# A change to a kernel

A Trainium2 kernel in Tile for eight cores. Each change is traced through the code before it is run; then its result is given, and at the end why.

## The inputs

From the reference program:

~~~python
D_MODEL = 1024
BATCH = 1
SEQ = 256
DEPTH = 1
DEC_BATCH = 1
DEC_SEQ = 256
PAST_LEN = 128
GRID_W = 64
NA_HEADS = 8
NA_HEAD_DIM = 64
NA_WIDTH = NA_HEADS * NA_HEAD_DIM
NA_ROWS = 8
NA_COLS = 16
NA_KEY_COLS = 2 * NA_COLS
SG_WIDTH = 512
SG_GROUPS = 4
SG_GROUP_DIM = SG_WIDTH // SG_GROUPS
SG_CHUNK = 128
CV_WIDTH = 512
CV_KERNEL = 31
IN_WIDTH = 3 * NA_WIDTH + 2 * SG_WIDTH + 2 * CV_WIDTH
SPLIT_POINTS = (NA_WIDTH, 2 * NA_WIDTH, 3 * NA_WIDTH, 3 * NA_WIDTH + SG_WIDTH,
                3 * NA_WIDTH + 2 * SG_WIDTH, 3 * NA_WIDTH + 2 * SG_WIDTH + CV_WIDTH)
N_BRANCH = 3
N_EXPERTS = 16
N_GROUPS = 4
EXPERTS_PER_GROUP = N_EXPERTS // N_GROUPS
TOP_K = 2
EXPERT_FF = 512
ALPHA = (2 * DEPTH) ** 0.25
BETA = (8 * DEPTH) ** -0.25
LN_EPS = 1e-5
NEG_INF = -1e30
kernel_name = "hybrid_na_sgmlp_conv_moe_encoder"
~~~

The reference program's inputs, by name, type and shape, before any split over the cores:

~~~text
x_prompt: bfloat16 [1, 256, 1024]
x_sample: bfloat16 [1, 256, 1024]
emb_ln_g: bfloat16 [1024]
emb_ln_b: bfloat16 [1024]
w_in: bfloat16 [1, 1024, 3584]
b_in: bfloat16 [1, 3584]
w_gate: bfloat16 [1, 1024, 3072]
b_gate: bfloat16 [1, 3072]
rpb: bfloat16 [1, 8, 15, 31]
w_a_o: bfloat16 [1, 512, 1024]
sg_ln_g: bfloat16 [1, 512]
sg_ln_b: bfloat16 [1, 512]
w_s: bfloat16 [1, 4, 128, 128]
b_s: bfloat16 [1, 4, 128]
w_b_o: bfloat16 [1, 512, 1024]
conv_w: bfloat16 [1, 31, 512]
conv_b: bfloat16 [1, 512]
cv_ln_g: bfloat16 [1, 512]
cv_ln_b: bfloat16 [1, 512]
w_c_o: bfloat16 [1, 512, 1024]
w_o: bfloat16 [1, 1024, 1024]
b_o: bfloat16 [1, 1024]
ln1_g: bfloat16 [1, 1024]
ln1_b: bfloat16 [1, 1024]
w_router: bfloat16 [1024, 16]
b_router: bfloat16 [16]
w_e1: bfloat16 [1, 16, 1024, 512]
w_e3: bfloat16 [1, 16, 1024, 512]
w_e2: bfloat16 [1, 16, 512, 1024]
ln2_g: bfloat16 [1, 1024]
ln2_b: bfloat16 [1, 1024]
~~~

## The kernel

This version passes the check below. Parts that the changes do not touch are left out, as marked.

~~~python
import numpy as np
import ml_dtypes
import concourse.bass as bass
import concourse.tile as tile
from concourse import mybir
from concourse.libnrt import (
    PhysicalAddress,
    get_dma_mask_from_physical,
    logical_to_physical_core_id,
)
from concourse.kernels.custom_comms.operand import DstId, remote_transfer
BF = mybir.dt.bfloat16
F32 = mybir.dt.float32
F16 = mybir.dt.float16
U32 = mybir.dt.uint32
ACT = mybir.ActivationFunctionType
ALU = mybir.AluOpType
AX = mybir.AxisListType
ENG = mybir.EngineType
ALPHA = 2.0 ** 0.25
EPS = 1e-5
NEG = -1e30
# ... lines 23 to 60 left out
def mask_of(engines):
    return sum(1 << e for e in engines)
def kernel(tc, ins, outs):
    nc = tc.nc
    pe, dve, act, pool, sp = nc.tensor, nc.vector, nc.scalar, nc.gpsimd, nc.sync
    def w(name):
        return ins[name]
# ... lines 68 to 93 left out
    ):
        _n = [0]
        def t(shape, dt=BF, name=None, tag=""):
            _n[0] += 1
            return sb.tile(shape, dt, name=f"{name or 't'}_{_n[0]}", tag=tag)
        def ps(shape, dt=F32, pl=None):
            _n[0] += 1
            return (pl or psA).tile(shape, dt, name=f"ps_{_n[0]}", tag="ps")
        SR = t([128, 8, 8], F32, "SR")
# ... lines 103 to 120 left out
        ) as cc:
            s_t, s_c, s_a, s_m, s_m1, s_x, s_g, s_y0, s_y1, s_f0, s_f1, s_x2, s_y2, s_n, s_z, s_h0, s_h1 = cc.sems
            with tc.manual_schedule():
                CB = t([128, 768], BF, "CB")
                CFb = t([128, 194], BF, "CFb")
                CF = t([128, 194], F32, "CF")
# ... lines 127 to 139 left out
                W = {n: t([128, 8, 128], BF, "W" + n, "W" + n) for n in ("q", "k", "v", "u", "s", "a", "g")}
                Wgt = [t([128, 8, 256], BF, f"Wgt{b}", f"Wgt{b}") for b in range(3)]
                RE = t([16, 128], BF, "RE")
                RA = t([39, 128], BF, "RA")
                RB = t([11, 128], BF, "RB")
                RC = t([16, 128], BF, "RC")
                ROWS = t([14, 512], BF, "ROWS")
# ... lines 147 to 150 left out
                WO = big[:].rearrange("p (k f) -> p k f", k=8)
# ... lines 152 to 156 left out
                def row(name, width=128):
                    a = w(name)
                    a = a[0] if len(a.shape) == 2 else a[:]
                    return a.rearrange("(k p) -> k p", p=width)
                def load_wo(k, n):
                    sp.dma_start(
                        out=WO[:, k : k + n, :],
                        in_=w("w_o")[0, 128 * k : 128 * (k + n), :].rearrange("(k p) f -> p k f", p=128),
                    )
                names = ("emb_ln_g", "emb_ln_b", "b_o", "ln1_g", "ln1_b", "ln2_g", "ln2_b")
                col = {"q": 0, "k": 512, "v": 1024, "u": 1536, "s": 2048, "a": 2560, "g": 3072}
                def load_row(n):
                    j = names.index(n)
                    sp.dma_start(out=ROWS[2 * j : 2 * j + 2, :], in_=row(n, 512))
                def load_x(m):
                    sp.dma_start(out=Wx[m][:], in_=w(f"w_{m}_o")[0].rearrange("(s p) f -> p s f", p=128))
                for arm in tc.SwitchCoreId([ENG.SP], n=128):
# ... lines 174 to 176 left out
                    def load_w(n):
                        c0 = col[n] + 128 * i
                        sp.dma_start(
                            out=W[n][:],
                            in_=w("w_in")[0, :, c0 : c0 + 128].rearrange("(k p) f -> p k f", p=128),
                        )
                    def load_t7(h):
                        base = w("rpb")[0, h, 4:11, :]
                        sp.dma_start(
                            out=T7[64 * h : 64 * h + 64, :, :],
                            in_=bass.AP(
                                tensor=base.tensor, offset=base.offset - 48, ap=[[1, 64], [31, 7], [1, 64]]
                            ),
                        )
                    def load_bgate(br):
                        c0 = br * 1024 + 256 * i
                        sp.dma_start(
                            out=RB[2 * br : 2 * br + 2, :],
                            in_=w("b_gate")[0, c0 : c0 + 256].rearrange("(m p) -> m p", p=128),
                        )
                    def load_rb(r_, n):
                        sp.dma_start(out=RB[r_ : r_ + 1, :], in_=w(n)[0] if n == "b_s" else w(n)[:, :])
                    def load_wgt(br):
                        c0 = br * 1024 + 256 * i
                        sp.dma_start(
                            out=Wgt[br][:],
                            in_=w("w_gate")[0, :, c0 : c0 + 256].rearrange("(k p) f -> p k f", p=128),
                        )
                    def load_xo(h):
                        sp.dma_start(
                            out=xo[h * 64 : h * 64 + 64, :],
                            in_=xb[0, 64 * i : 64 * i + 64, h * 512 : h * 512 + 512],
                        )
# ... lines 210 to 245 left out
                    load_row("emb_ln_b")
                def load_e(tiles, name, e, ks=slice(None)):
                    sp.dma_start(
                        out=tiles[e][:, ks], in_=w(name)[0, e].rearrange("(k p) f -> p k f", p=128)[:, ks]
                    )
                def hold(dst, src, eng=pool):
                    eng.tensor_copy(dst, src)
                mhalf = t([128, 4], F32, "mhalf")
                hp = t([128, 286], F16, "hp")
                wz = t([128, 128], BF, "wz")
                dve.memset(wz[:], 0.0)
                pool.memset(mhalf[:], -0.5)
                none8 = t([64, 8], F32, "none8")
                pool.memset(none8[:], -1.0)
                pool.memset(hp[:], 0.0)
                mkb = t([64, 9, 2], BF, "mkb")
                pool.memset(mkb[:], 0.0)
                pool.memset(onf[:], 1.0)
                epsc = t([128, 2], F32, "epsc")
                pool.memset(epsc[:, 0:1], 0.0)
                pool.memset(epsc[:, 1:2], EPS * 512.0)
                def rstd_of(var_ap, n):
                    ve = t([128, n], F32, "ve")
                    dve.tensor_scalar(ve[:], var_ap, EPS, None, op0=ALU.add)
                    r = t([128, n], F32, "rstd")
                    pool.tensor_tensor(r[:], ve[:], mhalf[:, 0:n], op=ALU.pow)
                    return r
                def pick(lo, n, rows):
                    return ident[0:rows, lo : lo + 1].broadcast_to([rows, n])
                def warm(n, wide=False):
                    pw = ps([128, 512])
                    for _ in range(n):
                        if wide:
                            pe.matmul(pw[:], lhsT=wz[:], rhs=CB[:, 0:512], start=True, stop=True)
                        else:
                            pe.matmul(pw[:, 0:128], lhsT=wz[:], rhs=wz[:], start=True, stop=True)
                def proj(n):
                    o = ps([128, 256])
                    for j, k in enumerate((0, 1, 5, 2, 6, 3, 7, 4)):
                        pe.matmul(o[:], lhsT=W[n][:, k, :], rhs=xT[:, k, :], start=(j == 0), stop=(j == 7))
                    return o
# ... lines 287 to 304 left out
                def arrived(dst, sem, inc=16):
                    cc.wait_inc(sem, inc, acquire=[dst])
                def pair_sum(pq, part, j, n):
                    pe.matmul(pq[:], lhsT=pairavg, rhs=part, start=(j == 0), stop=(j == n - 1))
                def rstd_pair(pq):
                    m = t([128, 1], F32)
                    dve.tensor_copy(m[:], pq[:, 0:1])
                    ve = t([128, 1], F32)
                    dve.scalar_tensor_tensor(
                        ve[:], m[:], m[:], pq[:, 1:2], op0=ALU.mult, op1=ALU.subtract, reverse1=True
                    )
                    r = t([128, 1], F32)
                    pool.tensor_tensor(r[:], ve[:], mhalf[:, 0:1], op=ALU.pow)
                    return m, r
                def sum_sq(src, dst):
                    junk = t([128, 512], BF, "junk", "xg_")
                    act.activation(junk[:, 0 : src.shape[-1]], src, ACT.Square, accum_out=dst)
                hv = {}
                def spread(n, scale=1.0, pool_=None):
                    j = names.index(n)
                    ph = ps([128, 512], F32, pool_ or psB)
                    for h in range(2):
                        pe.matmul(
                            ph[64 * h : 64 * h + 64, :], lhsT=pick(2 * j + h, 64, 14), rhs=ROWS[:],
                            start=True, stop=True,
                        )
                    hv[n] = t([128, 512], F32, n, f"hv{j % 5}")
                    act.activation(hv[n][:], ph[:], ACT.Copy, scale=scale)
                warm(48)
                ident16 = t([128, 128], F16, "ident16")
# ... lines 335 to 344 left out
                def x_stats(T, h):
                    dve.bn_stats(st0[T][:, h, :], xin[T][:, h * 512 : h * 512 + 512])
                def x_rstd(T):
                    dve.bn_aggr(mv0[T][:], st0[T][:])
                    return rstd_of(mv0[T][:, 1:2], 1)
                def x_norm(T, r):
                    dve.tensor_scalar(
                        xh[T][:], xin[T][:], mv0[T][:, 0:1], r[:], op0=ALU.subtract, op1=ALU.mult
                    )
# ... lines 354 to 356 left out
                def x_transpose(T):
                    ts = slice(T * 128, T * 128 + 128)
                    for k in (4, 5, 6, 7, 0, 1, 2, 3) if T == 0 else (0, 1, 2, 3, 5, 6, 7, 4):
                        if k < 4:
                            dst = tpA[:, k, ts]
                        elif T == 0:
                            dst = tpB[0][:, k - 4, :]
                        else:
                            dst = tpD[:] if k == 4 else tpB[1][:, k - 5, :]
                        pe.transpose(dst, xh[T][:, k * 128 : k * 128 + 128], ident16[:])
                def x_drain_act(T):
                    for k in range(4 + T, 8):
                        act.activation(
                            xT[:, k, T * 128 : T * 128 + 128], tpB[T][:, k - 4 - T, :], ACT.Identity,
                            bias=embb[:, k : k + 1], scale=embg[:, k : k + 1],
                        )
                def x_drain_dve():
                    for k in range(5):
                        dve.tensor_scalar(
                            xT[:, k, :] if k < 4 else xT[:, k, 128:256], tpA[:, k, :] if k < 4 else tpD[:],
                            embg[:, k : k + 1], embb[:, k : k + 1], op0=ALU.mult, op1=ALU.add,
                        )
# ... lines 379 to 388 left out
                PA = t([128, 39], F32, "PA")
# ... lines 390 to 395 left out
                x_drain_dve()
                pool.tensor_copy(idf[:], ident)
                cw = PA[:, 0:31]
                bcf = PA[:, 31:38]
                bq8 = t([128, 1], F32, "bq8")
                bg2 = t([128, 1], F32, "bg2")
                pool.tensor_scalar(bg2[:], bcf[:, 6:7], 0.5, None, op0=ALU.mult)
                pool.tensor_scalar(bq8[:], bcf[:, 0:1], 0.125, None, op0=ALU.mult)
                NP = 21
                dg = yrt[:, 0 : NP * 128].rearrange("p (k c) -> p k c", c=128)
                for k in range(NP):
                    if k % 3 == 2:
                        pool.tensor_scalar(dg[:, k, :], ident, cw[:, k : k + 1], None, op0=ALU.mult)
                    elif k % 4 == 0:
                        act.mul(dg[:, k, :], ident, cw[:, k : k + 1])
                    else:
                        dve.tensor_scalar(dg[:, k, :], ident, cw[:, k : k + 1], None, op0=ALU.mult)
                pool.tensor_tensor(
                    T7[:], T7[:], maskn.unsqueeze(1).broadcast_to([128, 7, 64]), op=ALU.add
                )
# ... lines 416 to 438 left out
                ST = t([128, 4, 2], F32, "ST")
                def own_stats(j, src):
                    st = t([128, 6], F32)
                    dve.bn_stats(st[:], src)
                    return lambda: dve.bn_aggr(ST[:, j, :], st[:])
# ... lines 444 to 507 left out
                def gate_part(br, m):
                    pz = ps([128, 256])
                    def part(lo, hi):
                        for k in range(lo, hi):
                            pe.matmul(
                                pz[:], lhsT=Wgt[br][:, k, m * 128 : m * 128 + 128], rhs=xT[:, k, :],
                                start=(k == 0), stop=(k == 7),
                            )
                    j = br * 2 + m
                    def drain():
                        act.activation(tg[:, br, m, :], pz[:], ACT.Tanh, bias=PH[:, j : j + 1], scale=0.5)
                    return part, drain
                def gate_mm(br, m):
                    part, drain = gate_part(br, m)
                    part(0, 8)
                    return drain
# ... lines 524 to 526 left out
                PB = t([128, 11], F32, "PB")
# ... lines 528 to 535 left out
                def scores(T):
                    both = [(slice(h * 64, h * 64 + 64), ps([128, 256])) for h in range(2)]
                    for rr in range(2):
                        r0 = 3 - 2 * T - rr
# ... lines 540 to 551 left out
                P_ = {}
                rsum = t([128, 4], F32, "rsum")
                def soft(T, h):
                    s_ = scs[T, h]
                    nm = t([128, 1], F32)
                    dve.tensor_reduce(nm[:], s_[:], axis=AX.X, op=ALU.max, negate=True)
                    Pe = t([128, 256], F16)
                    j = TH.index((T, h))
                    act.activation(
                        Pe[:], s_[:], ACT.Exp, bias=nm[:], scale=1.0, accum_out=rsum[:, j : j + 1]
                    )
                    P_[T, h] = Pe
                TH = [(0, 0), (0, 1), (1, 0), (1, 1)]
                for T in range(2):
                    scores(T)
                PH = t([128, 8], F32, "PH")
                pool.tensor_scalar(PH[:], PB[:, 0:8], 0.5, None, op0=ALU.mult)
                g20()
                own = (dve.partition_id() // 4) * 32
# ... lines 571 to 588 left out
                RR = t([128, 128], F32, "RR")
# ... lines 590 to 631 left out
                def normalise(h):
                    dve.reciprocal(rinv[:, 2 * h : 2 * h + 2], rsum[:, 2 * h : 2 * h + 2])
                    for j in (2 * h, 2 * h + 1):
                        Pb[TH[j]] = t([128, 256], F16)
                        dve.tensor_scalar(Pb[TH[j]][:], P_[TH[j]][:], rinv[:, j : j + 1], None, op0=ALU.mult)
# ... lines 637 to 655 left out
                load_row("ln2_g")
                load_row("ln2_b")
                PTs = []
                for T in range(2):
# ... lines 660 to 665 left out
                    PT = t([128, 2, 2, 128], F16)
# ... lines 667 to 678 left out
                for T in range(2):
                    for kt in range(2):
                        for h in range(2):
                            hs = slice(h * 64, h * 64 + 64)
                            pe.matmul(
                                po[hs, T * 128 : T * 128 + 128], lhsT=vsb[:, kt, hs], rhs=PTs[T][:, h, kt, :],
# ... lines 685 to 715 left out
                for n, m in (("c", 0), ("b", 0), ("c", 1), ("a", 0), ("b", 1), ("a", 1)):
# ... lines 717 to 728 left out
                    elif br == 1:
                        ob_ = o
                        if m == 0:
                            pool.tensor_tensor(acc[m][:], o[:], acc[m][:], op=ALU.add)
                    else:
                        if m == 1:
# ... lines 735 to 752 left out
                PC = t([128, 16], F32, "PC")
# ... lines 754 to 759 left out
                hold(E3w[0][0:1, 0, 0:1], mgs[1][0:1, 0, 0:1])
                load_e(E3w, "w_e3", 0, slice(0, 4))
                wrg = t([128, 8, 16], F32, "wrg")
                wrb = t([128, 8, 16], F32, "wrb")
                pool.tensor_tensor(
                    wrg[:], wr[:], PC[:, 0:8].unsqueeze(2).broadcast_to([128, 8, 16]), op=ALU.mult
                )
                pool.tensor_tensor(
                    wrb[:], wr[:], PC[:, 8:16].unsqueeze(2).broadcast_to([128, 8, 16]), op=ALU.mult
                )
                xg_ = t([128, 512], F32, "xg_", "xg_")
                dve.scalar_tensor_tensor(
                    xg_[:], xo[:], mo[:], hv["emb_ln_g"][:], op0=ALU.subtract, op1=ALU.mult
                )
                xnA = t([128, 512], F32, "xn", "xn")
                dve.scalar_tensor_tensor(xnA[:], xg_[:], ro[:], hv["emb_ln_b"][:], op0=ALU.mult, op1=ALU.add)
                pys = [ps([128, 256]) for _ in range(2)]
                for n in range(2):
# ... lines 778 to 785 left out
                pq1 = psB.tile([128, 2], F32, name="pq1", tag="ps")
                y1T = t([128, 4, 128], F32, "y1T", "Wv")
                for m, n in ((0, 0), (0, 1), (1, 0), (1, 1)):
                    if (m, n) == (1, 0):
                        pair_sum(pq1, epsc[:], 0, 3)
                    ns = slice(n * 256, n * 256 + 256)
                    py = pys[n]
                    for k in range(4):
# ... lines 794 to 805 left out
                pl = psA.tile([64, 16], F32, name="plog", tag="ps")
                def logits(n):
                    for c in ((0,), (1, 2, 3))[n]:
                        for h in range(2):
                            pe.matmul(
                                pl[:], lhsT=y1T[:, c, h * 64 : h * 64 + 64], rhs=wrg[:, h * 4 + c, :],
                                start=(c == 0 and h == 0), stop=(c == 3 and h == 1),
                            )
                def turn(n):
                    ptr = ps([128, 2, 128])
                    for c in range(2):
                        pe.transpose(ptr[:, c, :], y1[:, (2 * n + c) * 128 : (2 * n + c) * 128 + 128], identf)
                    (act.copy if n else dve.tensor_copy)(y1T[:, 2 * n : 2 * n + 2, :], ptr[:])
# ... lines 819 to 833 left out
                def send_x(n):
                    yc = t([128, 256], F16, f"yc{n}")
                    dve.tensor_scalar(
                        yc[:], y1[:, n * 256 : n * 256 + 256], m1, r1[:], op0=ALU.subtract, op1=ALU.mult
                    )
                    sem = (s_x, s_x2)[n]
                    inc = cc.remote_dma_broadcast_einops(xa[n], yc[:], remote_sem=sem, repeat="R p f -> S p R f")
                    return xa[n], sem, inc
# ... lines 842 to 888 left out
                hold(E3w[0][0:1, 4, 0:1], gate[0:1, 0, 0:1])
                load_e(E3w, "w_e3", 0, slice(4, 8))
                hold(E1w[1][0:1, 0, 0:1], gate[0:1, 0, 0:1])
                load_e(E1w, "w_e1", 1)
# ... lines 893 to 909 left out
                for R in range(8):
                    for e in range(2):
                        eng = pool if e and R in (3, 5, 7) else dve
                        eng.tensor_scalar(
                            Pm[:, R, e, :], iota1, qs[:, R, e : e + 1], None, op0=ALU.is_equal
                        )
# ... lines 916 to 918 left out
                gtb = t([64, 8, 2], F16, "gtb")
                pool.tensor_tensor(rden[:], gt[:, :, 2], none8[:], op=ALU.pow)
                pool.tensor_tensor(
                    gtb[:], gt[:, :, 0:2], rden[:].unsqueeze(2).broadcast_to([64, 8, 2]), op=ALU.mult
                )
                dgt = t([64, 2, 8, 64], F16, "dgt")
                for e in range(2):
                    pool.tensor_tensor(
                        dgt[:, e],
                        ident16[0:64, 0:64].unsqueeze(1).broadcast_to([64, 8, 64]),
# ... lines 929 to 933 left out
                xg = t([128, 8, 256], F16, "xg", "Wgt2")
                for cs in ((0, 1), (2,), (3,)):
                    pgs = {(c, h): ps([128, 256]) for c in cs for h in range(2)}
                    for R in range(8):
                        for c in cs:
                            for h in range(2):
                                hs = slice(h * 64, h * 64 + 64)
                                lo = c % 2 * 128
                                pe.matmul(
# ... lines 943 to 945 left out
                                )
                    for c in cs:
                        dve.tensor_scalar(
                            xg[:, c, :], pgs[c, 0][:], PC[:, c : c + 1], PC[:, 8 + c : 9 + c],
# ... lines 950 to 956 left out
                def transpose_slots(e):
                    ptp = ps([128, 512], F32, psB)
                    for R in range(8):
                        pe.matmul(
                            ptp[:, R * 64 : R * 64 + 64], lhsT=Pm[0:64, R, e, :], rhs=dgt[:, e, R, :],
                            start=True, stop=True,
                        )
                    dve.tensor_scalar(PTm[:, e, :], ptp[:], 0.5, None, op0=ALU.mult)
                cx = t([128, 4], F32, "cx")
                cadj = t([128, 2], F32, "cadj")
                sp_ = t([128, 2], F32, "sp_")
                dve.tensor_tensor(cx[:, 0:1], cnt[:, 0:1], cnt[:, 1:2], op=ALU.add)
                dve.tensor_scalar(cx[:, 1:2], cx[:, 0:1], 256.0, None, op0=ALU.is_gt)
                dve.tensor_scalar(cx[:, 2:4], cnt[:], cx[:, 1:2], None, op0=ALU.mult)
                dve.tensor_tensor(sp_[:, 0:2], cnt[:], cx[:, 2:4], op=ALU.subtract)
                dve.scalar_tensor_tensor(cadj[:], cnt[:], 128.0, cx[:, 2:4], op0=ALU.min, op1=ALU.max)
                dve.tensor_scalar(cx[:, 0:2], sp_[:], -128.0, 0.0, op0=ALU.add, op1=ALU.max)
                spi = t([128, 1], mybir.dt.int32, "spi")
                dve.tensor_tensor(spi[:], cx[:, 0:1], cx[:, 1:2], op=ALU.subtract)
                cti = t([128, 2], mybir.dt.int32, "cti")
                dve.tensor_copy(cti[:], cadj[:])
                inc = cc.remote_dma_broadcast_einops(cn[:], cadj[:], remote_sem=s_n, repeat="R p f -> S p R f")
                cc.wait_inc(s_n, inc, acquire=[cn[:]])
                Yt = t([128, 2, 2, 512], BF, "Yt", "Wgt1")
                hTs = []
                for e in range(2):
                    p1 = ps([128, 4, 128])
                    p3 = ps([128, 4, 128])
                    ks = (0, 4, 1, 5, 2, 6, 3, 7)
                    def hidden(wt, pt_, m, js):
                        for j in js:
                            pe.matmul(
                                pt_[:, m, :], lhsT=wt[:, ks[j], m * 128 : m * 128 + 128],
                                rhs=xg[:, ks[j], e * 128 : e * 128 + 128], start=(j == 0), stop=(j == 7),
                            )
                    for js in (range(6), range(6, 8)):
                        hidden(E1w[e], p1, 0, js)
                        hidden(E3w[e], p3, 0, js)
                    for m in range(1, 4):
                        hidden(E1w[e], p1, m, range(8))
                    transpose_slots(e)
                    for m in range(1, 4):
                        hidden(E3w[e], p3, m, range(8))
                    th = t([128, 4, 128], F32, "th", f"xin{e}")
                    act.activation(th[:], p1[:], ACT.Tanh, scale=0.5)
                    sl = t([128, 4, 128], F32, "sl", f"xh{e}")
                    dve.scalar_tensor_tensor(sl[:], th[:], 1.0, p1[:], op0=ALU.add, op1=ALU.mult)
                    hT = t([128, 4, 128], BF, "hT", f"hT{e}")
                    dve.tensor_tensor(hT[:], sl[:], p3[:], op=ALU.mult)
                    hTs.append(hT)
                    if e == 0:
                        z1 = t([128, 512], F32, "z1", "Wk")
                        dve.scalar_tensor_tensor(z1[:], y1[:], m1, hv["ln1_g"][:], op0=ALU.subtract, op1=ALU.mult)
                        x1 = t([128, 512], F32, "x1", "Wu")
                        dve.scalar_tensor_tensor(x1[:], z1[:], r1[:], hv["ln1_b"][:], op0=ALU.mult, op1=ALU.add)
                dum2 = t([128, 1], F32, "dum2")
                act.activation(dum2[:], onf[:, 0:1], ACT.Sqrt)
                pieces = ((0, 256), (256, 128), (384, 128))
                def second(n, e):
                    lo, wd = pieces[n]
                    pY = ps([128, 2, wd])
                    for m in range(4):
                        pe.matmul(
                            pY[:], lhsT=hTs[e][:, m, :],
                            rhs=E2w[e][:, m, :].rearrange("p (h f) -> p h f", h=2)[:, :, lo : lo + wd],
                            start=(m == 0), stop=(m == 3),
                        )
                    if e == 0:
                        dve.tensor_copy(Yt[:, e, :, lo : lo + wd], pY[:])
                    else:
                        act.copy(Yt[:, e, :, lo : lo + wd], pY[:])
                def combine(n):
                    lo, wd = pieces[n]
                    yp = t([128, 8, wd], BF, f"yp{n}", ("Wgt0", "Wxc", "Wxb")[n])
                    q = 512 // wd
                    for j, S in enumerate(range(0, 8, q)):
                        pm = ps([128, q, wd])
                        for s in range(q):
                            for e in range(2):
                                for h in range(2):
                                    pe.matmul(
                                        pm[64 * h : 64 * h + 64, s, :],
                                        lhsT=PTm[:, e, (S + s) * 64 : (S + s) * 64 + 64],
                                        rhs=Yt[:, e, h, lo : lo + wd], start=(e == 0), stop=(e == 1),
                                    )
                        if j % 2 == 0:
                            dve.tensor_copy(yp[:, S : S + q, :], pm[:])
                        else:
                            act.copy(yp[:, S : S + q, :], pm[:])
                    sem = (s_y0, s_y1, s_y2)[n]
                    inc = cc.remote_dma_broadcast_einops(
                        yr[n], yp[:], remote_sem=sem, rearrange="R p S f -> S p R f"
                    )
                    return yr[n], sem, inc
                y2 = t([128, 512], F32, "y2", "Ws")
                sts = t([128, 2, 3], F32, "sts")
                pq2 = psB.tile([128, 1], F32, name="pq2", tag="ps")
                def collect(n):
                    lo, wd = pieces[n]
                    cs = slice(lo, lo + wd)
                    py2 = ps([128, wd])
                    for R in range(8):
                        pe.matmul(py2[:], lhsT=ident, rhs=yr[n][:, R, :], start=(R == 0), stop=(R == 7))
                    dve.scalar_tensor_tensor(
                        y2[:, cs], py2[:], 1.0, x1[:, cs], op0=ALU.mult, op1=ALU.add, accum_out=sts[:, 0, n : n + 1]
                    )
                    sum_sq(y2[:, cs], sts[:, 1, n : n + 1])
                def slots_to_rows(Pj, e):
                    ptp = ps([128, 512], F32, psB)
                    for R in range(8):
                        pe.matmul(
                            ptp[:, R * 64 : R * 64 + 64], lhsT=Pj[0:64, R, :], rhs=dgt[:, e, R, :],
                            start=True, stop=True,
                        )
                    return ptp
                def chunk(e, a, b, drain):
                    qj = t([128, 8], F32, "qj")
                    dve.tensor_scalar(qj[:], qs[:, :, e], a, b, op0=ALU.mult, op1=ALU.add)
                    Pj = t([128, 8, 128], F16, "Pj", "xT")
                    for R in range(8):
                        dve.tensor_scalar(Pj[:, R, :], iota1, qj[:, R : R + 1], None, op0=ALU.is_equal)
                    pg = [ps([128, 512]) for _ in range(2)]
                    for R in range(8):
                        for h in range(2):
                            hs = slice(h * 64, h * 64 + 64)
                            pe.matmul(
                                pg[h][:], lhsT=Pj[hs, R, :], rhs=xat[hs, :, R, :], start=(R == 0), stop=(R == 7)
                            )
                    ptp = slots_to_rows(Pj, e)
                    xs = t([128, 2, 512], F16, "xs", "Wxc")
                    dve.tensor_copy(xs[:, 0], pg[0][:])
                    act.copy(xs[:, 1], pg[1][:])
                    xj = t([128, 8, 128], F16, "xj", "Wgt2")
                    for h in range(2):
                        pt = ps([128, 4, 128], F16)
                        for c in range(4):
                            pe.transpose(pt[:, c, :], xs[:, h, c * 128 : c * 128 + 128], ident16[:])
                        for c in range(4):
                            d = c + 4 * h
                            if h == 0:
                                dve.tensor_scalar(
                                    xj[:, d, :], pt[:, c, :], PC[:, d : d + 1], PC[:, 8 + d : 9 + d],
                                    op0=ALU.mult, op1=ALU.add,
                                )
                            else:
                                act.activation(
                                    xj[:, d, :], pt[:, c, :], ACT.Identity, bias=PC[:, 8 + d : 9 + d],
                                    scale=PC[:, d : d + 1],
                                )
                    drain(ptp)
                    p1, p3 = ps([128, 512]), ps([128, 512])
                    for wt, pt_ in ((E1w[e], p1), (E3w[e], p3)):
                        for k in range(8):
                            pe.matmul(pt_[:], lhsT=xj[:, k, :], rhs=wt[:, k, :], start=(k == 0), stop=(k == 7))
                    th = t([128, 512], F32, "th", "xin0")
                    act.activation(th[:], p1[:], ACT.Tanh, scale=0.5)
                    sl = t([128, 512], F32, "sl", "xh0")
                    dve.scalar_tensor_tensor(sl[:], th[:], 1.0, p1[:], op0=ALU.add, op1=ALU.mult)
                    hs_ = t([128, 512], BF, "hs", "hT0")
                    dve.tensor_tensor(hs_[:], sl[:], p3[:], op=ALU.mult)
                    pth = ps([128, 4, 128], BF)
                    for m in range(4):
                        pe.transpose(pth[:, m, :], hs_[:, m * 128 : m * 128 + 128], ident)
                    hj = t([128, 4, 128], BF, "hj", "hT1")
                    act.copy(hj[:], pth[:])
                    return hj
                def spill(e):
                    d = 1 - e
                    mk = t([128, 2], F32, "mk")
                    dve.tensor_scalar(mk[:, 0:1], pcol, sp_[:, e : e + 1], 256.0, op0=ALU.add, op1=ALU.is_gt)
                    dve.tensor_scalar(mk[:, 1:2], mk[:, 0:1], -1.0, 1.0, op0=ALU.mult, op1=ALU.add)
                    def add_rows(ptp):
                        dve.scalar_tensor_tensor(PTm[:, d, :], ptp[:], 0.5, PTm[:, d, :], op0=ALU.mult, op1=ALU.add)
                    hj = chunk(e, -1.0, 257.0, add_rows)
                    Yj = t([128, 2, 512], F32, "Yj", "Wgt0")
                    for h in range(2):
                        pY = ps([128, 512])
                        for m in range(4):
                            pe.matmul(
                                pY[:], lhsT=hj[:, m, :], rhs=E2w[e][:, m, h * 512 : h * 512 + 512],
                                start=(m == 0), stop=(m == 3),
                            )
                        act.activation(Yj[:, h, :], pY[:], ACT.Copy, scale=mk[:, 0:1])
                        dve.scalar_tensor_tensor(
                            Yt[:, d, h, :], Yt[:, d, h, :], mk[:, 1:2], Yj[:, h, :], op0=ALU.mult, op1=ALU.add
                        )
                    act.activation(mk[:, 0:1], mk[:, 0:1], ACT.Sqrt)
                for n, e in ((0, 0), (0, 1), (1, 0), (2, 0), (1, 1), (2, 1)):
                    second(n, e)
                spr = nc.values_load(
                    spi[0:1, 0:1], engines=[ENG.PE, ENG.DVE, ENG.Activation], min_val=-128, max_val=128
                )
                with tc.If(spr != 0):
                    with tc.If(spr > 0):
                        spill(0)
                    with tc.If(spr < 0):
                        spill(1)
                sent = []
                for n in range(3):
                    sent.append(combine(n))
                    if n == 1:
                        cni = t([128, 1], mybir.dt.int32, "cni")
                        dve.tensor_reduce(cni[:], cn[:].rearrange("p r e -> p (r e)"), axis=AX.X, op=ALU.max)
                for a in sent:
                    arrived(*a)
                warm(8)
                def norm2(y, pq, pm, tz, to):
                    z = t([128, 512], F32, "z2", tz)
                    ob = t([128, 512], BF, "ob", to)
                    m = t([128, 1], F32)
                    dve.tensor_reduce(m[:], pm[:], axis=AX.X, op=ALU.add)
                    m2 = t([128, 1], F32)
                    pool.tensor_scalar(m2[:], m[:], m[:], -1.0, op0=ALU.mult, op1=ALU.mult)
                    sd = t([128, 1], F32)
                    act.activation(sd[:], pq[:], ACT.Sqrt, bias=m2[:])
                    dve.scalar_tensor_tensor(
                        z[:], y[:], m[:], hv["ln2_g"][:], op0=ALU.subtract, op1=ALU.mult
                    )
                    rs = t([128, 1], F32)
                    dve.reciprocal(rs[:], sd[:])
                    dve.scalar_tensor_tensor(ob[:], z[:], rs[:], hv["ln2_b"][:], op0=ALU.mult, op1=ALU.add)
                    return ob
                pair_sum(pq2, epsc[:, 1:2], 0, 4)
                for n in range(3):
                    collect(n)
                pm2 = psA.tile([128, 3], F32, name="pm2", tag="ps")
                pair_sum(pq2, sts[:, 1, 0:1], 1, 4)
                pair_sum(pm2, sts[:, 0, :], 0, 1)
                for n in range(1, 3):
                    pair_sum(pq2, sts[:, 1, n : n + 1], n + 1, 4)
                ob = norm2(y2, pq2, pm2, "Wa", "ob")
                def send_out(ob, dst, sems):
                    for arm in tc.SwitchCoreId([ENG.Pool], n=128):
                        me = arm.logical % 8
                        if me == 0:
                            for h, sem in enumerate(sems):
                                cc.wait_inc(sem, 56, acquire=[dst[64 * h : 64 * h + 64]])
                            continue
                        ((pa, en),) = routes(arm, [0], 8)
                        for h, sem in enumerate(sems):
                            hs = slice(64 * h, 64 * h + 64)
                            cc.remote_dma_fused(
                                [
                                    remote_transfer(
                                        dst_ids=[DstId(rid=pa.rid, pnc=pa.pnc)],
                                        dma_engine_mask=mask_of(en),
                                        remote_sem=sem.sem,
                                        src=ob[hs, :],
                                        dst=dst[hs, me, :],
                                    )
                                ]
                            )
                def store_out(ob, src, eng, kind):
                    for arm in tc.SwitchCoreId([kind], n=128):
                        if arm.logical % 8 == 0:
                            for h in range(2):
                                eng.dma_start(
                                    out=outs[0][0, 0:64, h * 512 : h * 512 + 512], in_=ob[h * 64 : h * 64 + 64, :]
                                )
                            for h in range(2):
                                for b in range(2):
                                    r0 = 1 - b
                                    eng.dma_start(
                                        out=outs[b][0, 64 * r0 : 256, h * 512 : h * 512 + 512].rearrange(
                                            "(r p) f -> p r f", p=64
                                        ),
                                        in_=src[h * 64 : h * 64 + 64, 4 * b + r0 : 4 * b + 4, :],
                                    )
                send_out(ob, fin, (s_f0, s_f1))
                for d in (SR, Fcs, Fa, *mgr, cn, gt):
                    sp.keepalive_nop([sp.lower_ap(d[0:1, 0, :])])
                for d in (*xa, *yr):
                    sp.keepalive_nop([sp.lower_ap(d[0:1, 0, :])])
                store_out(ob, fin, sp, ENG.SP)
                most = nc.values_load(
                    cni[0:1, 0:1], engines=[ENG.PE, ENG.DVE, ENG.Activation, ENG.Pool], min_val=0, max_val=512
                )
                ypx = yrt[:].rearrange("p (r f) -> p r f", r=8)
                yx = big[:, 0:4096].rearrange("p (r f) -> p r f", r=8)
                fin2 = big[:, 4096:8192].rearrange("p (r f) -> p r f", r=8)
                def more(e, j):
                    PTj = t([128, 512], F16, "PTj", "Wg")
                    hj = chunk(
                        e, 1.0, -128.0 * j, lambda ptp: dve.tensor_scalar(PTj[:], ptp[:], 0.5, None, op0=ALU.mult)
                    )
                    Yj = t([128, 2, 512], BF, "Yj", "Wgt1")
                    for h in range(2):
                        pY = ps([128, 512])
                        for m in range(4):
                            pe.matmul(
                                pY[:], lhsT=hj[:, m, :], rhs=E2w[e][:, m, h * 512 : h * 512 + 512],
                                start=(m == 0), stop=(m == 3),
                            )
                        dve.tensor_copy(Yj[:, h, :], pY[:])
                    for S in range(8):
                        pm = ps([128, 512])
                        for h in range(2):
                            pe.matmul(
                                pm[64 * h : 64 * h + 64, :], lhsT=PTj[:, S * 64 : S * 64 + 64], rhs=Yj[:, h, :],
                                start=True, stop=True,
                            )
                        dve.tensor_tensor(ypx[:, S, :], pm[:], ypx[:, S, :], op=ALU.add)
                with tc.If(most > 128):
                    dve.memset(yrt[:], 0.0)
                    for e in range(2):
                        ct = nc.values_load(
                            cti[0:1, e : e + 1], engines=[ENG.PE, ENG.DVE, ENG.Activation], min_val=0, max_val=512
                        )
                        with tc.If(ct > 128):
                            more(e, 1)
                            with tc.If(ct > 256):
                                more(e, 2)
                                with tc.If(ct > 384):
                                    more(e, 3)
                    inc = cc.remote_dma_broadcast_einops(yx, ypx, remote_sem=s_z, rearrange="R p S f -> S p R f")
                    cc.wait_inc(s_z, inc, acquire=[yx])
                    px = ps([128, 512])
                    for R in range(8):
                        pe.matmul(px[:], lhsT=ident, rhs=yx[:, R, :], start=(R == 0), stop=(R == 7))
                    y2x = t([128, 512], F32, "y2x", "Wu")
                    stx = t([128, 2], F32, "stx")
                    dve.scalar_tensor_tensor(
                        y2x[:], px[:], 1.0, y2[:], op0=ALU.mult, op1=ALU.add, accum_out=stx[:, 0:1]
                    )
                    sum_sq(y2x[:], stx[:, 1:2])
                    pmx = ps([128, 1], F32, psB)
                    pair_sum(pmx, stx[:, 0:1], 0, 1)
                    pqx = ps([128, 1], F32, psB)
                    pair_sum(pqx, epsc[:, 1:2], 0, 2)
                    pair_sum(pqx, stx[:, 1:2], 1, 2)
                    obx = norm2(y2x, pqx, pmx, "Wk", "Wv")
                    send_out(obx, fin2, (s_h0, s_h1))
                    store_out(obx, fin2, pool, ENG.Pool)
~~~

## The check

Each version is built for the chip and then run in the instruction-level simulator with its race detector on. The run must end, and the outputs must be finite and agree with the reference within bounds. A version can fail by a data race, a semaphore race, a deadlock, NaN or inf, wrong values, a read of memory that it has not written, or a refusal by the build. The simulator fills memory that was never written with NaN and refuses most reads of bytes that still belong to an earlier tile. Tile gives a tile its slot at its first write; tiles of one tag take their slots in the order in which the code first writes them, while other ready work may be reordered; a deadlock over slots is found when the kernel is built. The race detector takes semaphore waits and drains, with what follows from them, as order. Queue order serves between TensorE's matmuls and transposes, except in the row-tile case below; on another engine it does not order a compute instruction's write after an earlier compute instruction's read, whatever the distance. It also counts as data races, when nothing orders them, two engines on one PSUM bank and 32-partition quadrant, reads included; two matmuls from different row tiles of one tiling mode into one bank and quadrant; and two Pool instructions in which different Q7 cores both read or both write the same 16 partitions, the cores being counted from each operand's start partition. A wait on an engine's compute instruction covers its earlier compute instructions. Most reads of SBUF or PSUM bytes last written under another tensor's name are refused, padding included.

## Change 1, to the kernel above

~~~diff
--- before.py
+++ after.py
@@ -1174,7 +1174,10 @@
                     )
                     rs = t([128, 1], F32)
                     dve.reciprocal(rs[:], sd[:])
-                    dve.scalar_tensor_tensor(ob[:], z[:], rs[:], hv["ln2_b"][:], op0=ALU.mult, op1=ALU.add)
+                    for eng, cs in ((dve, slice(0, 384)), (pool, slice(384, 512))):
+                        eng.scalar_tensor_tensor(
+                            ob[:, cs], z[:, cs], rs[:], hv["ln2_b"][:, cs], op0=ALU.mult, op1=ALU.add
+                        )
                     return ob
                 pair_sum(pq2, epsc[:, 1:2], 0, 4)
                 for n in range(3):
~~~

### Trace

1. The diff has one hunk, in `norm2`. The single DVE `scalar_tensor_tensor` that wrote `ob[:]` becomes two instructions. DVE takes columns 0..383 and Pool takes 384..511. Touched are `ob` (bf16, [128,512], tag `ob`, or `Wv` in the second call), `z` (tag `Wa` or `Wk`), `rs` ([128,1] F32) and `hv["ln2_b"]`. No PSUM bank, semaphore argument, tile shape or tag changes.

2. Coverage: `slice(0, 384)` and `slice(384, 512)` have widths 384 and 128, total 512. They neither overlap nor leave a gap. In bf16 bytes, DVE writes 0..767 and Pool writes 768..1023 of each partition. Each slice indexes `ob`, `z` and `hv["ln2_b"]` alike, and `rs[:]` is one value per partition. The arithmetic stays `z * rs + ln2_b`, with the same rounding target.

3. Could Pool touch PSUM, which the Trainium skill's PSUM page forbids? `z = t([128, 512], F32, "z2", tz)` and `rs = t([128, 1], F32)` come from `sb.tile`, `ob` does too, and `hv[n] = t([128, 512], F32, n, f"hv{j % 5}")` is SBUF as well. The PSUM tile `ph` in `spread` is read by ScalarE only. The operands are legal in memory.

4. Is the instruction itself legal on Pool? The printed code issues `pool.tensor_scalar(m2[:], m[:], m[:], -1.0, ...)` with a pointer scalar, and `pool.tensor_tensor(acc[m][:], o[:], acc[m][:], op=ALU.add)`. Those show a per-partition scalar and a two-tensor read separately. No printed line issues `scalar_tensor_tensor` on Pool. The Trainium skill does not say whether Pool accepts this opcode. This remains an open risk of refusal, with no line either way.

5. Does Pool read before its producers finish? `z` is written by DVE in the preceding `scalar_tensor_tensor`, and `rs` by `dve.reciprocal(rs[:], sd[:])`. Both are tracked tile accesses, so Pool receives a wait on DVE. The wait for `rs`, the later write, also covers `z`. `hv["ln2_b"]` is written by `act.activation(hv[n][:], ...)`, a tracked ScalarE write under that name. No input lacks a named writer.

6. Can the two writes to `ob` race? Their byte ranges are disjoint by step 2. The read ranges of `z` and `hv["ln2_b"]` are disjoint too, and sharing `rs` is read against read on different engines. The SBUF port pair can block one engine, but that is a lock rather than a data race.

7. Pool against Pool: the earlier Pool instruction in `norm2` writes `m2` from `m`. The new one reads `z`, `rs`, `hv` and writes `ob`, every operand starting at partition 0. Core k therefore serves partitions 16k..16k+15 in both, and no two cores share a 16-partition group. The DVE neighbour also starts every operand in quadrant 0, so it is not the mixed-quadrant form that hangs.

8. Who reads `ob` next? On cores 1..7, `src=ob[hs, :]` goes out through `remote_dma_fused` for h=0 and h=1. Each source contains all 512 columns and hence both writers' ranges. Pool program order alone would not make its write visible to a DMA, but the access is to a tracked tile, so its dependencies include Pool's completion and DVE's. On core 0, `in_=ob[h * 64 : h * 64 + 64, :]` is issued from SP twice, again depending on both writers. `routes` is partly left out and is not altered.

9. Could the Pool instruction be stuck behind a Pool wait? It precedes `send_out(ob, fin, (s_f0, s_f1))` in code, so core 0's `cc.wait_inc(sem, 56, ...)` comes after it. Each peer also finishes its own slice before sending. Semaphore counts stay at 56, and no cycle forms.

10. Second call: `obx = norm2(y2x, pqx, pmx, "Wk", "Wv")` is inside `tc.If(most > 128)`. The register for `most` is loaded on `ENG.Pool` too, so Pool takes the same branch. `obx` first writes the `Wv` slot with DVE, then Pool fills the tail after that slot allocation. The former occupant `y1T` has its last reads in `logits`, well before. The store on `pool` reads both ranges of `obx` with tracked dependencies.

11. The riskiest access in data terms is the DMA read of `ob[:, 384:512]` just after Pool wrote it. The tracked source `ob[hs, :]` closes it. Race, hang, stale bytes and wrong values all close. What stays open is the opcode on Pool, on which nothing printed decides. The forecast is a pass with substantial uncertainty, and a build refusal is the only strong alternative.

Verdict before the run: it passes the check (chance of passing: 54 in 100).

### Result

The version was refused by the build.

~~~text
ValueError: I-6852: Engine Pool is invalid for TensorScalarPtr instruction. Must be DVE. A scalar_tensor_tensor runs only on the Vector engine (DVE), and the compiler refuses the program. Use nc.vector.scalar_tensor_tensor
~~~

## Trying a fix

Step 4 left this open, and I-6852 settles it: Pool refuses `scalar_tensor_tensor`, the message's TensorScalarPtr, which must be DVE. The `pool` entry of the added loop is the fault. Pool's 128 columns need the multiply and the add as separate `tensor_scalar` and `tensor_tensor` instructions, forms Pool already runs.

~~~diff
--- before.py
+++ after.py
@@ -1175,8 +1175,10 @@
                     rs = t([128, 1], F32)
                     dve.reciprocal(rs[:], sd[:])
-                    for eng, cs in ((dve, slice(0, 384)), (pool, slice(384, 512))):
-                        eng.scalar_tensor_tensor(
-                            ob[:, cs], z[:, cs], rs[:], hv["ln2_b"][:, cs], op0=ALU.mult, op1=ALU.add
-                        )
+                    lo, hi = slice(0, 384), slice(384, 512)
+                    dve.scalar_tensor_tensor(
+                        ob[:, lo], z[:, lo], rs[:], hv["ln2_b"][:, lo], op0=ALU.mult, op1=ALU.add
+                    )
+                    pool.tensor_scalar(z[:, hi], z[:, hi], rs[:], None, op0=ALU.mult)
+                    pool.tensor_tensor(ob[:, hi], z[:, hi], hv["ln2_b"][:, hi], op=ALU.add)
                     return ob
                 pair_sum(pq2, epsc[:, 1:2], 0, 4)
~~~

Both Pool forms stand in the passing kernel, so the build should accept them. The product stays F32 in `z[:, 384:512]`, which nobody reads later, and no tile or slot is added. The new risk is the write and re-read of `z` on Pool. Tile tracks it, and all operands start at partition 0, so each Q7 core keeps its own 16 partitions. DVE touches only columns 0..383. A pass is likely. Chance of passing: 88 in 100.

The patched version passed the check.

The run confirms that Pool takes `tensor_scalar` and `tensor_tensor` here and that the split outputs stay within bounds; it was not run on a chip. The patch cures the fault and keeps the split of `ob`: DVE writes columns 0..383 and Pool writes 384..511. Only that last DVE instruction is limited to columns 0..383, since an earlier DVE instruction still writes all 512 columns of `z`. The patch gives up the single fused Pool instruction for two, the first of which rewrites its columns of F32 `z` in place. No other printed `scalar_tensor_tensor` is on Pool.

## Why change 1 failed

The deciding rule comes from the build's message: a fused operation with two tensor inputs and a scalar, `scalar_tensor_tensor`, is accepted on the Vector engine alone. A pointer scalar by itself is no obstacle, since the passing kernel gives Pool `pool.tensor_scalar(m2[:], m[:], m[:], -1.0, op0=ALU.mult, op1=ALU.mult)`. Before the change these lines were safe because `dve` issued the whole operation.

On a chip. The build refuses this version, so no program exists and nothing reaches a chip.

The trace in hindsight. Step 4 met the cause and left it undecided: "No printed line issues `scalar_tensor_tensor` on Pool". Step 11 still forecast a pass, which the verdict put at 54 in 100.

The printed code gave a warning, though not proof: each printed `scalar_tensor_tensor` of the passing kernel is on `dve`, while Pool computes with `tensor_scalar`, `tensor_tensor` and `tensor_copy`. An operation new to its engine deserved more weight than the race checks, which matter only once the build accepts it. The patched version's pass agrees with the finding that the two column ranges do not conflict.

Step 9 treats `cc.wait_inc(sem, 56, ...)` as something Pool could be held behind. As written it executes nothing and makes later accesses to `dst` wait, so the question was void; the finding of no cycle stands.

To carry over. When a change moves an instruction to another engine, settle first whether that engine accepts this exact operation. `scalar_tensor_tensor` is accepted on DVE only, even though Pool accepts `tensor_scalar` with a pointer scalar and `tensor_tensor`.
